# Hybrid transformer block: mLSTM, differential attention, squared-ReLU MLP with Winograd-style products

A Trainium2 kernel in Tile, and a series of changes to it. Each change is traced through the code, then its result is given.

The kernel normalises the input, projects it with split high and low F32R operands (`mm3` adds three matmuls per product), and passes it through an mLSTM branch and a differential attention branch. Attention runs as a software pipeline over 32 items: a full turn issues logits for one item and later stages for earlier items, and `att_turn` transposes every finished group of four into a tile `mix[half][NH + h]`. Generators such as `output_gates` and the first half's `out_product` wait in `pending`, and `step()` resumes them between attention turns at the rate held in `rate`. `out_product` multiplies the eight `mix` tiles of a half by `w_o`, adds the slice of `xT` and stores the sum in `y_dram`. The feed-forward part is a table of timed calls made with `when`; it forms block products, squares the ReLU, parks results in `g_dram` and reads them back for the second product.

## The inputs

The reference program's inputs, by name, type and shape:

~~~text
x: float32 [1, 1024, 1024]
norm1_g: float32 [1, 1024]
w_in: float32 [1, 1024, 3600]
conv_w: float32 [1, 5, 1024]
conv_b: float32 [1, 1024]
gate_b: float32 [1, 4, 4]
mlstm_norm_g: float32 [1, 512]
q_norm_g: float32 [1, 64]
k_norm_g: float32 [1, 64]
lambdas: float32 [1, 4, 64]
diff_norm_g: float32 [1, 512]
rel_bias: float32 [32, 4]
w_out: float32 [1, 1024, 1024]
norm2_g: float32 [1, 1024]
w_ff1: float32 [1, 1024, 4096]
w_ff2: float32 [1, 4096, 1024]
~~~

## The kernel

This version passes the check below. Parts that the changes do not touch are left out, as marked.

~~~python
import math
from contextlib import ExitStack, nullcontext
import concourse.bass as bass
import concourse.tile as tile
from concourse import mybir
from concourse._compat import with_exitstack
from concourse.masks import make_identity
F32 = mybir.dt.float32
F32R = mybir.dt.float32r
AF = mybir.ActivationFunctionType
ALU = mybir.AluOpType
PSUM = bass.MemoryType.PSUM
P = 128
S = 1024
D = 1024
KT = D // P
NC = S // P
NH = 4
HB = 512
EPS = 1e-6
LAM_INIT = 0.8 - 0.6 * math.exp(-0.3 * 0)
BIG = 1e30
N_FF = 32
N_PAIR = N_FF // 2
N_FIRST = 6
NTOE = 1408
V_G1 = 0
V_CW = 8
V_CB = 48
V_MG = 56
V_DG = 60
V_G2 = 64
V_QG = 72
V_KG = 73
V_GI = 74
V_GF = 75
V_LM = 76
V_N = V_LM + 256
@with_exitstack
def hybrid_block_kernel(ctx: ExitStack, tc: tile.TileContext, xT, w_v, w_kg, w_c, w_va, w_qa, w_o, w_1, w_2, vec, rel, onehot, outT):
    nc = tc.nc
    const = ctx.enter_context(tc.tile_pool(reuse_waits="tile", name="const", bufs=1))
# ... lines 43 to 55 left out
    ident = const.tile([P, P], F32, name="ident")
    make_identity(nc, ident)
    ones = const.tile([P, P], F32, name="ones")
    nc.gpsimd.memset(ones, 1.0)
    vecs = const.tile([P, V_N], F32, name="vecs")
    nc.sync.dma_start(vecs[:, 0:V_CW], vec[:, 0:V_CW])
    def vcol(i, n=1):
        return vecs[:, i : i + n]
    cst = const.tile([P, 32], F32, name="cst")
# ... lines 65 to 67 left out
    mhalf = const.tile([P, 16], F32, name="mhalf")
    nc.gpsimd.memset(mhalf, -0.5)
    def rsqrt(out, x, n):
        return nc.gpsimd.tensor_tensor(out, x, mhalf[:, 0:n], op=ALU.pow)
    mg, dg, g2, nqk, lms, nlam = (cst[:, a:b] for a, b in ((4, 8), (8, 12), (12, 20), (20, 21), (22, 24), (24, 25)))
# ... lines 73 to 85 left out
    decb = const.tile([P, 64], F32, name="decb")
    ucol = const.tile([P, 64], F32, name="ucol")
    wcol = const.tile([P, 64], F32, name="wcol")
    fcol = const.tile([P, 64], F32, name="fcol")
    actx = ExitStack()
    apool = actx.enter_context(tc.tile_pool(reuse_waits="tile", name="apool", bufs=1))
    hhi = [apool.tile([P, S], F32R, name=f"hhi{k}") for k in range(KT)]
    hlo = [apool.tile([P, S], F32R, name=f"hlo{k}") for k in range(KT)]
    rb = apool.tile([P, S], F32, name="rb")
    rcol = apool.tile([P, NC], F32, name="rcol")
    def split_tiles(pool, tag, bufs, raw_pool, raw_bufs, lo_eng, name, width=1024):
        raw = raw_pool.tile([P, width], F32, tag="raw", name=f"raw_{name}", bufs=raw_bufs)
        hi = pool.tile([P, width], F32R, tag=f"{tag}h", name=f"hi_{name}", bufs=bufs)
        lo = pool.tile([P, width], F32R, tag=f"{tag}l", name=f"lo_{name}", bufs=bufs)
        def load(src, at, n):
            sl = slice(at, at + n)
            nc.sync.dma_start(raw[:, sl], src[:, sl])
            with issued():
                nc.scalar.activation(hi[:, sl], raw[:, sl], AF.Copy)
            lo_eng.tensor_tensor(lo[:, sl], raw[:, sl], hi[:, sl].bitcast(F32), op=ALU.subtract)
        return hi, lo, load
    def split(pool, src, tag, raw_pool, bufs, raw_bufs, lo_eng, name):
        hi, lo, load = split_tiles(pool, tag, bufs, raw_pool, raw_bufs, lo_eng, name)
        load(src, 0, 1024)
        return hi, lo
    latest = [None]
    copied, earlier = [None], []
    def act(*args, **kw):
        copied[0] = nc.scalar.activation(*args, **kw).ins
    def issued():
        i = earlier[-4] if len(earlier) >= 4 else None
        return tc.issue_after(i) if i is not None else nullcontext()
    loaded = [None]
    def mm3(out, ahi, alo, bhi, blo, start, stop):
        nc.tensor.matmul(out, ahi, bhi, start=start, stop=False)
        nc.tensor.matmul(out, ahi, blo, start=False, stop=False)
        latest[0] = nc.tensor.matmul(out, alo, bhi, start=False, stop=stop).ins
    w2ctx, wctx = ExitStack(), ExitStack()
    wpools = [(w2ctx.enter_context(tc.tile_pool(reuse_waits="tile", name="wpool2", bufs=1)), 2)]
    wpools.append((wctx.enter_context(tc.tile_pool(reuse_waits="tile", name="wpool3", bufs=1)), 3))
    wturn = [0]
    def wstage(name, lo_eng):
        pool, bufs = wpools[0 if len(wpools) == 1 or wturn[0] % 5 < 2 else 1]
        wturn[0] += 1
        return split_tiles(pool, "w", bufs, wpools[0][0], 2, lo_eng, name, 1056)
    def wsplit(src, name, lo_eng=None, n=1024):
        hi, lo, load = wstage(name, lo_eng or nc.gpsimd)
        load(src, 0, n)
        return hi[:, 0:n], lo[:, 0:n]
    gctx = ExitStack()
    gp = gctx.enter_context(tc.tile_pool(reuse_waits="tile", name="gates", bufs=1, side="right"))
    kgctx = ExitStack()
    kgp = kgctx.enter_context(tc.tile_pool(reuse_waits="tile", name="kgp", bufs=1, side="right"))
    sctx = ExitStack()
    stp = sctx.enter_context(tc.tile_pool(reuse_waits="tile", name="start", bufs=2, side="right"))
    with tc.tile_pool(reuse_waits="tile", name="ps0", bufs=8, space=PSUM) as ps0:
        acc = stp.tile([P, S], F32, name="acc", bufs=1)
        pv = [ps0.tile([P, HB], F32, tag="pv", name=f"pv{t}") for t in range(NC)]
        for _ in range(12):
            nc.tensor.matmul(pv[0][:, 0:P], ones, ones, start=True, stop=True)
        for k in range(KT):
            parts = (4, 2)[k] if k < 2 else 1
            n = S // parts
            xt = stp.tile([P, S], F32, tag="xt", name=f"xt{k}", bufs=3)
# ... lines 150 to 166 left out
            else:
                sq = stp.tile([P, S], F32, tag="sq", name=f"sq{k}")
# ... lines 169 to 185 left out
        vr = [stp.tile([P, S], F32, tag="xt" if i < 3 else "sq", name=f"vr{i}", bufs=3 if i < 3 else 2) for i in range(4)]
# ... lines 187 to 193 left out
    psM = mctx.enter_context(tc.tile_pool(reuse_waits="tile", name="psM", bufs=2, space=PSUM))
    psctxA = ExitStack()
    psA = psctxA.enter_context(tc.tile_pool(reuse_waits="tile", name="psA", bufs=2, space=PSUM))
    pending = []
    rate = [1, 1]
    def step():
        rate[1] += rate[0]
        n = int(rate[1])
        rate[1] -= n
        with tc.issue_after(latest[0]):
            while n > 0 and pending:
                try:
                    next(pending[0])
                    n -= 1
                except StopIteration:
                    pending.pop(0)
    def drain():
        while pending:
            step()
    def proj(src, name):
        earlier.append(copied[0])
        whi, wlo = wsplit(src, name)
        p = psA.tile([P, S], F32, tag="pj", name=f"pj_{name}")
        for half in range(2):
            sl = slice(half * HB, (half + 1) * HB)
            for k in range(KT):
                kk = slice(k * P, (k + 1) * P)
                mm3(p[:, sl], whi[:, kk], wlo[:, kk], hhi[k][:, sl], hlo[k][:, sl], k == 0, k == KT - 1)
                if k % 4 == 3:
                    step()
        return p
    def head_norm(pool, src, z, t, name):
        zt = z
        nc.scalar.activation(zt.rearrange("p (a b) -> p a b", a=src.shape[1]), src, AF.Copy, scale=rcol[:, t : t + 1])
        sq = pool.tile([P, 8, 64], F32, tag="zsq", name=f"zsq{name}{t}", bufs=2)
        nc.scalar.activation(sq.rearrange("p a b -> p (a b)"), zt, AF.Square)
        ss = pool.tile([P, 8], F32, tag="zss", name=f"zss{name}{t}", bufs=2)
# ... lines 231 to 238 left out
    def norm_end():
        if ends:
            ends.pop()()
    def head_turn(pool, tag, bufs, z, g, is_q):
# ... lines 243 to 246 left out
        for h in range(NH):
            p = psM.tile([P, HB], F32, tag="sA", name=f"pz{is_q}{g}{h}")
            for t in range(4):
                nc.tensor.transpose(p[:, t * P : (t + 1) * P], z[:, t, h * P : (h + 1) * P], ident)
            zz = pool.tile([P, 2, HB], F32, tag=tag, name=f"zz{is_q}{g}{h}", bufs=bufs).bitcast(F32R)
# ... lines 252 to 269 left out
    def distance_bias():
        rt = kgp.tile([32, 32], F32, name="rt")
        nc.gpsimd.memset(rt, 0.0)
        nc.sync.dma_start(rt[:, 0:NH], rel)
        rts = kgp.tile([32, 2, 32], F32R, name="rts")
# ... lines 275 to 277 left out
        for i in range(4):
            sl = slice(i * HB, (i + 1) * HB)
            oh = kgp.tile([32, HB], F32R, tag="oh", name=f"oh{i}", bufs=3)
            nc.gpsimd.dma_start(oh, onehot[:, sl])
            bt = kgp.tile([NH, HB], F32, tag="bt", name=f"bt{i}", bufs=2)
            pb = psM.tile([P, HB], F32, tag="sA", name=f"pbt{i}")
# ... lines 284 to 288 left out
    def first_norms():
        pc = psM.tile([P, HB], F32, tag="sA", name="prc")
        for t in range(NC):
            nc.tensor.matmul(pc[:, t : t + 1], acc[:, t * P : (t + 1) * P], ones[:, 0:1], start=True, stop=True)
        nc.vector.tensor_scalar(rcol, pc[:, 0:NC], 1.0 / D, EPS, op0=ALU.mult, op1=ALU.add)
        rsqrt(rcol, rcol, NC)
        for t in range(NC):
            nc.vector.tensor_scalar(vr[t], vr[t], rcol[:, t : t + 1], None, op0=ALU.mult)
            nc.scalar.dma_start(vm_dram[t], vr[t])
        sctx.close()
    wkg = [wsplit(w_kg[i], f"kg{i}", n=1056) for i in range(4)]
    wkg = [[a.rearrange("p (i j n) -> p i j n", i=2, j=2) for a in w] for w in wkg]
    gt = gp.tile([P, 2, 8, NC], F32, name="gt")
    z1 = gp.tile([P, 4, HB], F32, name="z1")
    zs = [kgp.tile([P, 4, HB], F32, tag="z", name=f"z{i}", bufs=2) for i in range(2)]
    pkg = {}
    for t in range(NC):
        if t < NC - 1:
            ts = (t,) if t < NC - 2 else (t, t + 1)
            for a in ts:
                pkg[a] = psA.tile([P, 2, HB], F32, tag="pj", name=f"pkg{a}")
# ... lines 310 to 323 left out
        if t == 1:
            for i in range(2):
                pb = psM.tile([P, HB], F32, tag="sA", name=f"prb{i}")
# ... lines 327 to 334 left out
    def gates():
        pt = psM.tile([P, HB], F32, tag="sA", name="pgt")
        for i in range(2):
            nc.tensor.transpose(pt[0:64, i * P : (i + 1) * P], gt[:, i].rearrange("p r c -> p (r c)"), ident)
        it = gp.tile([64, P], F32, name="it")
        ft = gp.tile([64, P], F32, name="ft")
        nc.vector.tensor_scalar(it, pt[0:64, 0:P], vecs[0:64, V_GI : V_GI + 1], None, op0=ALU.add)
        nc.vector.tensor_scalar(ft, pt[0:64, P : 2 * P], vecs[0:64, V_GF : V_GF + 1], None, op0=ALU.add)
        w = gp.tile([64, P], F32, name="w")
        nc.scalar.activation(w, ft, AF.Abs)
        nc.scalar.activation(w, w, AF.Exp, scale=-1.0)
        u1 = gp.tile([64, P], F32, name="u1")
        nc.vector.tensor_scalar(u1, w, 1.0, None, op0=ALU.add)
        l1 = gp.tile([64, P], F32, name="l1")
        nc.scalar.activation(l1, u1, AF.Ln)
        e1 = gp.tile([64, P], F32, name="e1")
# ... lines 351 to 359 left out
        b = gp.tile([64, P], F32, name="b")
        cm = gp.tile([64, P], F32, name="cm")
# ... lines 362 to 370 left out
        tails = gp.tile([64, 2], F32, name="tails")
# ... lines 372 to 376 left out
        er = [gp.tile([1, 72], F32, name=f"er{i}") for i in range(2)]
        pe = psM.tile([P, HB], F32, tag="sA", name="pe")
# ... lines 379 to 386 left out
        mo = gp.tile([1, 72], F32, name="mo")
# ... lines 388 to 391 left out
        mprow = gp.tile([1, 64], F32, name="mprow")
# ... lines 393 to 399 left out
        pm = psM.tile([P, HB], F32, tag="sA", name="pm")
        nc.tensor.matmul(pm[0:64, 0:1], mprow, one11, start=True, stop=True)
        mp = gp.tile([64, 1], F32, name="mp")
# ... lines 403 to 409 left out
        nml = gp.tile([64, 1], F32, name="nml")
        for (rows, _), at in zip(dirs, (P - 1, 0)):
            nc.vector.tensor_scalar(nml[rows, :], mt[rows, at : at + 1], -1.0, None, op0=ALU.mult)
        dec = gp.tile([64, 1], F32, name="dec")
# ... lines 414 to 421 left out
        pt = psM.tile([P, HB], F32, tag="sA", name="pt")
# ... lines 423 to 426 left out
    def row_block(src, name, lo_eng, done):
        w = [wsplit(src[i], f"{name}{i}", lo_eng) for i in range(4)]
        for tp in range(NC // 2):
            p = psA.tile([P, S], F32, tag="pj", name=f"p{name}{tp}")
# ... lines 431 to 447 left out
    zs.append(kgp.tile([P, 4, HB], F32, tag="z", name="z2", bufs=2))
    def qa_done(t, p):
        head_norm(kgp, p[:, None, :], (zs[2] if t < 4 else z1)[:, t % 4], t, "q")
        if t == 4:
            pending.append(distance_bias())
            pending.append(head_turn(kgp, "zz", 3, zs[2], 0, True))
# ... lines 454 to 459 left out
    mpool = mpctx.enter_context(tc.tile_pool(reuse_waits="tile", name="mpool", bufs=1, side="right"))
    pending.append(head_turn(mpool, "qs", 2, z1, 1, True))
    pad = mpool.tile([P, S + 4], F32, name="pad")
    nc.gpsimd.memset(pad[:, 0:2], 0.0)
    nc.gpsimd.memset(pad[:, S + 2 : S + 4], 0.0)
    def conv(c, tag):
        p = pj0 if c == 0 else proj(w_c[c], f"c{c}")
        xp = pad
        nc.vector.tensor_tensor(xp[:, 2 : S + 2], p, rb, op=ALU.mult)
        y = mpool.tile([P, S], F32, tag=tag, name=f"{tag}{c}", bufs=2)
        cw = V_CW + 5 * c
        nc.scalar.activation(y, xp[:, 0:S], AF.Identity, bias=vcol(V_CB + c), scale=vcol(cw))
        for j in range(1, 5):
            nc.vector.scalar_tensor_tensor(y, xp[:, j : j + S], vcol(cw + j), y, op0=ALU.mult, op1=ALU.add)
        nc.scalar.activation(y, y, AF.Silu)
        return y
    turns = []
    def mlstm(h, q, k):
        va = mpool.tile([P, NC, 129], F32, tag="va", name=f"va{h}", bufs=2)
        nc.gpsimd.memset(va[:, :, 128:129], 1.0)
        nc.sync.dma_start(va[:, :, 0:128], vm_dram[:, :, h * P : (h + 1) * P].rearrange("c p v -> p c v"))
        st = mpool.tile([P, NC, 2, 129], F32, tag="st", name=f"st{h}")
        idx = lambda d, c: d * 32 + h * 8 + c
        kts = []
        for g in range(2):
            pk = psM.tile([P, HB], F32, tag="sA", name=f"pk{h}{g}")
# ... lines 486 to 488 left out
            kt = mpool.tile([P, HB], F32, tag="kt", name=f"kt{h}{g}", bufs=2)
# ... lines 490 to 492 left out
        for g in range(2):
            for i in range(4):
                c = 4 * g + i
                d0, d1 = (0 if c < NC - 1 else 1), (2 if c > 0 else 1)
                wv = mpool.tile([P, 2, 129], F32, tag="wv", name=f"wv{h}{c}", bufs=4)
# ... lines 498 to 501 left out
                pd = psM.tile([P, 2, 129], F32, tag="tot", name=f"pd{h}{c}")
# ... lines 503 to 522 left out
        for g in range(2):
            e = mpool.tile([P, 2, HB], F32, tag="e", name=f"e{h}{g}", bufs=2)
            qs = mpool.tile([P, 2, HB], F32, tag="qs", name=f"qs{h}{g}", bufs=2)
# ... lines 526 to 542 left out
            ps = psM.tile([P, HB], F32, tag="sA", name=f"ps{h}{g}")
# ... lines 544 to 555 left out
        for g in range(2):
            e, qs = es[g]
            to = mpool.tile([P, 4, 2, 129], F32, tag="to", name=f"to{h}{g}", bufs=2)
            for i in range(4):
                c = 4 * g + i
                sl = slice(i * P, (i + 1) * P)
                pt = psM.tile([P, 2, 129], F32, tag="tot", name=f"tot{h}{c}")
# ... lines 563 to 570 left out
            nd = mpool.tile([P, 16], F32, tag="nd", name=f"nd{h}{g}", bufs=2)
# ... lines 572 to 589 left out
    def mlstm_turn(h, tos):
        for g in range(2):
            to = tos[g]
            po = psM.tile([P, HB], F32, tag="sA", name=f"po{h}{g}")
            for i in range(4):
                nc.tensor.transpose(po[:, i * P : (i + 1) * P], to[:, i, 0, 0:128], ident)
            mf = mpool.tile([P, HB], F32, tag="kt", name=f"mf{h}{g}", bufs=2)
            act(mf, po, AF.Copy, scale=mg[:, h : h + 1])
            nc.scalar.dma_start(mf_dram[h][g], mf)
            yield
# ... lines 600 to 604 left out
    def va_done(t, p):
        vt = z1[:, t % 4]
        nc.scalar.activation(vt, p, AF.Copy, scale=rcol[:, t : t + 1])
        nc.scalar.dma_start(va_dram[t], vt)
# ... lines 609 to 619 left out
    tpool = bctx.enter_context(tc.tile_pool(reuse_waits="tile", name="tpool", bufs=1, side="right"))
    mix = [[None] * KT for _ in range(2)]
    mix[0][NH:] = [tpool.tile([P, 2, HB], F32R, name=f"mix0{NH + h}") for h in range(NH)]
    spctx = ExitStack()
    spool = spctx.enter_context(tc.tile_pool(reuse_waits="tile", name="spool", bufs=1))
    psctx = ExitStack()
    psB = psctx.enter_context(tc.tile_pool(reuse_waits="tile", name="psB", bufs=1, space=PSUM))
    for tag, bufs in (("pl", 2), ("pav", 1), ("pw", 1)):
        psB.tile([P, S if tag == "pl" else HB], F32, tag=tag, name=f"{tag}_first", bufs=bufs)
    def output_gates():
        for h in range(NH):
            whi, wlo = wsplit(w_c[8 + h], f"o{h}", nc.vector if h < 2 else nc.gpsimd)
            for g in range(2):
                sl = slice(g * HB, (g + 1) * HB)
                p = psB.tile([P, HB], F32, tag="pw", name=f"po{h}{g}")
# ... lines 635 to 639 left out
                mf = spool.tile([P, HB], F32, tag="mf", name=f"mfo{h}{g}")
                loaded[0] = nc.sync.dma_start(mf, mf_dram[h][g]).ins
                so = spool.tile([P, HB], F32, tag="so", name=f"so{h}{g}")
# ... lines 643 to 645 left out
                mm = spool.tile([P, 2, HB], F32R, tag="mm", name=f"mm{h}{g}")
# ... lines 647 to 660 left out
    def att_load(it):
        h, half, hd = it.h, it.half, it.head
        hd.q = tpool.tile([P, 2, 2, HB], F32R, tag="q", name=f"q{half}{h}", bufs=2)
        for r in range(2):
            nc.gpsimd.dma_start(hd.q[r * 64 : r * 64 + 64], q_dram[h][half])
        hd.kk = tpool.tile([P, 2, S], F32R, tag="kk", name=f"kk{half}{h}", bufs=2)
        for g in range(2):
            nc.gpsimd.dma_start(
                hd.kk[:, :, g * HB : (g + 1) * HB], k_dram[h][g].rearrange("i p m t -> (i p) m t")
            )
        hd.toe = tpool.tile([P, NTOE], F32, tag="toe", name=f"toe{half}{h}", bufs=2)
        first = h * 2048 + 128 * (4 - 4 * half)
        nc.sync.dma_start(hd.toe, bass.AP(tensor=bt_dram.tensor, offset=bt_dram.offset + first, ap=[[1, P], [1, NTOE]]))
        hd.v = tpool.tile([P, NC, P], F32, tag="v", name=f"v{half}{h}", bufs=2)
        nc.sync.dma_start(hd.v, va_dram[:, :, h * P : (h + 1) * P].rearrange("c p v -> p c v"))
    def att_logits(it):
        h, qi, qb, hd = it.h, it.qi, it.qb, it.head
        it.sm = sm = tpool.tile([P, 8], F32, tag="sm", name=f"sm{qb}{h}", bufs=4)
        it.l = []
        for m in range(2):
            pl = psB.tile([P, S], F32, tag="pl", name=f"pl{qb}{h}{m}", bufs=2)
            for i in range(2):
                for kh in range(2):
                    sl = slice(kh * HB, (kh + 1) * HB)
                    nc.tensor.matmul(
                        pl[:, sl], hd.q[:, m, i, qi * P : (qi + 1) * P], hd.kk[:, m, sl], start=i == 0, stop=i == 1
                    )
            lt = tpool.tile([P, S], F32, tag=f"l{m}", name=f"l{qb}{h}{m}", bufs=3)
            off = 128 * (3 - qi)
            nc.vector.tensor_tensor_reduce(
                lt, pl, hd.toe[:, off : off + S], 1.0, 3.0e38, ALU.add, ALU.min, sm[:, m : m + 1]
            )
            nc.scalar.activation(lt, lt, AF.Exp, bias=sm[:, m : m + 1], scale=-1.0, accum_out=sm[:, 2 + m : 3 + m])
            it.l.append(lt)
    def att_weights(it):
        h, qb, sm = it.h, it.qb, it.sm
        s0, s1, rc = sm[:, 2:3], sm[:, 3:4], sm[:, 4:5]
        nc.vector.reciprocal(rc, s1)
        nc.vector.tensor_scalar(rc, rc, s0, nlam, op0=ALU.mult, op1=ALU.mult)
        a = it.l[0]
        nc.vector.scalar_tensor_tensor(a, it.l[1], rc, a, op0=ALU.mult, op1=ALU.add)
        it.ats = []
        for j2 in range(2):
            pa = psB.tile([P, HB], F32, tag="pa", name=f"pa{qb}{h}{j2}", bufs=2)
            for j in range(4):
                nc.tensor.transpose(pa[:, j * P : (j + 1) * P], a[:, (4 * j2 + j) * P : (4 * j2 + j + 1) * P], ident)
            at = tpool.tile([P, HB], F32, tag="at", name=f"at{qb}{h}{j2}", bufs=4)
            if j2 == 0:
                nc.vector.tensor_copy(at, pa)
            else:
                nc.scalar.activation(at, pa, AF.Copy)
            it.ats.append(at)
    def att_product(it):
        h, qb, sm = it.h, it.qb, it.sm
        s0 = sm[:, 2:3]
        pav = psB.tile([P, HB], F32, tag="pav", name=f"pav{qb}{h}")
        for c in range(NC):
            at = it.ats[c // 4][:, (c % 4) * P : (c % 4 + 1) * P]
            nc.tensor.matmul(pav[:, 0:P], at, it.head.v[:, c], start=c == 0, stop=c == NC - 1)
        it.on = tpool.tile([P, P], F32, tag="on", name=f"on{qb}{h}", bufs=6)
        nc.scalar.activation(it.on, pav[:, 0:P], AF.Square, accum_out=sm[:, 5:6])
        nc.gpsimd.tensor_scalar(sm[:, 6:7], s0, s0, P * EPS, op0=ALU.mult, op1=ALU.mult)
        nc.gpsimd.tensor_tensor(sm[:, 7:8], sm[:, 5:6], sm[:, 6:7], op=ALU.add)
        rsqrt(sm[:, 7:8], sm[:, 7:8], 1)
        nc.vector.tensor_scalar(it.on, pav[:, 0:P], sm[:, 7:8], None, op0=ALU.mult)
    def att_turn(items):
        h, half = items[0].h, items[0].half
        po = psB.tile([P, HB], F32, tag="pav", name=f"pt{half}{h}")
        for it in items:
            nc.tensor.transpose(po[:, it.qi * P : (it.qi + 1) * P], it.on, ident)
        pr = po.rearrange("p (b t) -> p b t", t=P)[:, :, ::-1]
        mv = mix[half][NH + h].rearrange("p i (b t) -> p i b t", t=P)
        nc.scalar.activation(mv[:, 0], pr, AF.Copy, scale=dg[:, h : h + 1])
        nc.vector.scalar_tensor_tensor(
            mv[:, 1], pr, dg[:, h : h + 1], mv[:, 0].bitcast(F32), op0=ALU.mult, op1=ALU.subtract
        )
    def load_mix(half):
        for h in range(NH):
            mix[half][h] = opool.tile([P, 2, HB], F32R, tag=f"mix{h}", name=f"mix{half}{h}")
            nc.gpsimd.dma_start(mix[half][h], mx_dram[h][half])
    r2, acc = {}, {}
    def out_product(half, psum):
        sl = slice(half * HB, (half + 1) * HB)
        acc[half] = opool.tile([P, HB], F32, tag="yacc", name=f"yacc{half}")
        order = (0, 1, 2, 3, 4, 5, 6, 7) if half == 0 else (4, 5, 6, 0, 1, 2, 3, 7)
        ps, ws = {}, {}
        def load(n):
            if n < KT:
                ws[n] = split(opool, w_o[n], "wo", opool, 3, 2, nc.gpsimd if half == 0 else nc.vector, f"wo{half}{n}")
        def part(n, first, end):
            if first == 0:
                if half == 1:
                    load(n)
                else:
                    load(n + 2)
                    nc.sync.dma_start(y[half][n], xT[n][:, sl])
                ps[n] = psum(n)
            (whi, wlo), p = ws[n], ps[n]
            for j in range(first, end):
                k = order[j]
                kt = slice(k * P, (k + 1) * P)
                mm3(p, whi[:, kt], wlo[:, kt], mix[half][k][:, 0], mix[half][k][:, 1], j == 0, j == KT - 1)
        if half == 0:
            load(0)
            load(1)
            yield
        else:
            part(0, 0, KT - 1)
            part(1, 0, KT // 2)
            yield
            part(1, KT // 2, KT - 1)
        for n in range(KT):
            if half == 1 and n < 2:
                part(n, KT - 1, KT)
            else:
                part(n, 0, KT // 2)
                yield
                part(n, KT // 2, KT)
            p = ps[n]
            yt = y[half][n]
            if half == 1:
                nc.sync.dma_start(yt, xT[n][:, sl])
            nc.vector.tensor_tensor(yt, p, yt, op=ALU.add)
            if n == 0:
                nc.scalar.activation(acc[half], yt, AF.Square)
            else:
                sq = opool.tile([P, HB], F32, tag="ysq", name=f"ysq{half}{n}", bufs=1)
                nc.scalar.activation(sq, yt, AF.Square)
                nc.vector.tensor_tensor(acc[half], acc[half], sq, op=ALU.add)
            nc.scalar.dma_start(y_dram[half][n], yt)
            yield
    def row_norms(half):
        pc = psF.tile([P, HB], F32, tag="q2", name=f"pr2{half}")
        for t in range(4):
            nc.tensor.matmul(pc[:, t : t + 1], acc[half][:, t * P : (t + 1) * P], ones[:, 0:1], start=True, stop=True)
        rc = mpool2.tile([P, 4], F32, tag="rc", name=f"rc2{half}")
        nc.vector.tensor_scalar(rc, pc[:, 0:4], D * EPS, None, op0=ALU.add)
        rsqrt(rc, rc, 4)
        yield
        p = psF.tile([P, HB], F32, tag="q3", name=f"pb2{half}")
        for t in range(4):
            nc.tensor.matmul(p[:, t * P : (t + 1) * P], rc[:, t : t + 1].to_broadcast([P, P]), ident, start=True, stop=True)
        r2[half] = mpool2.tile([P, HB], F32, tag=("v", "w")[half], name=f"r2{half}")
        nc.vector.tensor_copy(r2[half], p)
    att_load(items[0])
    pending.append(output_gates())
    rate[0] = 1
    for _ in range(5):
        step()
    rate[0] = 0.8
    for n in range(35):
        if n < 32:
            att_logits(items[n])
        if n > 2:
            att_product(items[n - 3])
        if n % 4 == 1 and n + 3 < 32:
            with tc.issue_after(loaded[0]):
                att_load(items[n + 3])
        if n % 4 == 3 and n > 3:
            att_turn(items[n - 7 : n - 3])
        if n == 14:
# ... lines 822 to 825 left out
            ypool = ctx.enter_context(tc.tile_pool(reuse_waits="tile", name="ypool", bufs=1))
            yq = [[ypool.tile([P, 2, HB], F32, tag=f"y0_{j}", name=f"y0_{j}") for j in range(KT // 2)]]
            y = [[yq[0][n // 2][:, n % 2] for n in range(KT)]]
            cctx = ExitStack()
            opool = cctx.enter_context(tc.tile_pool(reuse_waits="tile", name="opool", bufs=1))
            mix[1][NH:] = [opool.tile([P, 2, HB], F32R, name=f"mix1{NH + h}") for h in range(NH)]
            load_mix(0)
            work = out_product(0, lambda n: psB.tile([P, HB], F32, tag="pw", name=f"pw0{n}"))
            next(work)
        if n == 18:
            rate[0] = 1
            pending.append(work)
        step()
        if 1 < n < 34:
            att_weights(items[n - 2])
    drain()
    load_mix(1)
    def psum1(n):
        if n < 2:
            return psB.tile([P, HB], F32, tag=("pw", "pa")[n], name=f"pw1{n}", bufs=n + 1)
        return psF.tile([P, HB], F32, tag=f"q{4 + n % 4}", name=f"pw1{n}")
    work = out_product(1, psum1)
    next(work)
    att_turn(items[28:32])
    bctx.close()
    mctx2, fctx = ExitStack(), ExitStack()
    mpool2 = mctx2.enter_context(tc.tile_pool(reuse_waits="tile", name="mpool2", bufs=1, side="right"))
    y1pool = mctx2.enter_context(tc.tile_pool(reuse_waits="tile", name="y1pool", bufs=1, side="right"))
    xctx = ExitStack()
    xpool = xctx.enter_context(tc.tile_pool(reuse_waits="tile", name="xpool", bufs=1, side="right"))
    yq.append([y1pool.tile([P, 2, HB], F32, tag=f"y1_{j}", name=f"y1_{j}") for j in range(KT // 2)])
    y.append([yq[1][n // 2][:, n % 2] for n in range(KT)])
    def parts(pool, name, shape, tag=None, bufs=1):
        return [pool.tile(shape, F32R, tag=f"{tag or name}{x}", name=f"{name}{x}", bufs=bufs) for x in "hl"]
    def cut_hi(dst, src, idx=slice(None)):
        nc.scalar.activation(dst[0][idx], src, AF.Copy)
    def cut_lo(dst, src, idx=slice(None)):
        nc.vector.tensor_tensor(dst[1][idx], src, dst[0][idx].bitcast(F32), op=ALU.subtract)
    def cut(*args):
        cut_hi(*args)
        cut_lo(*args)
# ... lines 867 to 871 left out
    def load_e(c, again=False):
        raw_e[c] = mpool2.tile([P, 2, HB], F32, tag="re", name=f"re{c}{'b' if again else ''}", bufs=2)
        nc.sync.dma_start(raw_e[c].rearrange("p a b -> p (a b)"), w_1[2 * c])
    def load_o(c):
        if c % 2 == 0:
            raw_o[c] = mpool2.tile([P, 2, HB], F32, tag="ro", name=f"ro{c}")
        else:
            raw_o[c] = ypool.tile([P, 2, HB], F32, tag="y0_0", name=f"ro{c}")
        nc.sync.dma_start(raw_o[c].rearrange("p a b -> p (a b)"), w_1[2 * c + 1])
    def w_a(c):
        return (*wa, wb, we)[c] if c < 4 else wa[c % 2]
    def normed(l, j):
        for n in (2 * j, 2 * j + 1):
            nc.vector.scalar_tensor_tensor(y[l][n], y[l][n], g2[:, n : n + 1], r2[l], op0=ALU.mult, op1=ALU.mult)
    def block(k, l):
        return [yq[l][2 * k], yq[l][2 * k + 1]]
    def x_part(i, src, j):
        return xf[i], src[j], (slice(None), slice(2 * j, 2 * j + 2))
    load_e(0)
    load_e(1)
    next(work)
    psctx.close()
    psF = ctx.enter_context(tc.tile_pool(reuse_waits="tile", name="psF", bufs=1, space=PSUM))
    norms = row_norms(0)
    next(norms)
    for n, _ in enumerate(work):
        if n == 1:
            next(norms, None)
        if 2 <= n < 6:
            j = n - 2
            normed(0, j)
            cut(*x_part(1 + j // 2, block(j // 2, 0), j % 2))
        if 5 <= n < 9:
            cut(w_a(n - 5), raw_e[n - 5])
            if n < 7:
                load_e(n - 3)
    cctx.close()
    x2pool = fctx.enter_context(tc.tile_pool(reuse_waits="tile", name="x2pool", bufs=1))
# ... lines 910 to 913 left out
    def when(t, f, *args):
        table.append((t, len(table), f, args))
    bank = {}
    def product(p, wf, wi, i, start, stop):
        for k in range(4):
            kt = slice(k * P, (k + 1) * P)
            wh, wl = (x[wi][:, kt] for x in wf)
            xh, xl = (x[:, k] for x in xf[i])
            go = start and k == 0
            nc.tensor.matmul(p, wh, xh, start=go, stop=False, skip_group_check=True)
            nc.tensor.matmul(p, wh, xl, start=False, stop=False, skip_group_check=True)
            nc.tensor.matmul(p, wl, xh, start=False, stop=stop and k == 3, skip_group_check=True)
    def psum(c, x):
        q = 4 * (c % 2) + x
        if x == 0 and c < N_FIRST:
            q = (0, 1, 4, 5, 6, 7)[c]
        bank[c, x] = psF.tile([P, HB], F32, tag=f"q{q}", name=f"m{c}_{x}")
        return bank[c, x]
    at = lambda i: (slice(None), i)
    ops = {
# ... lines 934 to 936 left out
        5: lambda c: product(psum(c, 2), we, at(1), 5, True, True),
        7: lambda c: product(psum(c, 3), we, at(0), 7, True, True),
        3: lambda c: product(bank[c, 2], wb, at(1), 3, False, True),
        4: lambda c: product(bank[c, 3], wd[c % 2], at(slice(None)), 4, False, True),
    }
    ends_at, begin = {}, {}
    for c in range(N_FIRST):
        when(max(2 * c - 1, 0), ops[1], c)
        ends_at[1, c] = max(2 * c, 1)
        t = min(2 * c + 2, 2 * N_FIRST - 1)
        when(t, ops[2], c)
        ends_at[2, c] = t + 1
    t = 2 * N_FIRST
    for c in range(N_PAIR):
        begin[c] = t
        for i in (6, 5, 7, 3, 4) if c < N_FIRST else (1, 6, 5, 7, 2, 3, 4):
            when(t, ops[i], c)
            t += 1
            ends_at[i, c] = t
    begin[N_PAIR] = T2 = t
    t1, tv, tw, sq1, sq2, gs1, gs2 = {}, {}, {}, {}, {}, {}, {}
    sub, add = ALU.subtract, ALU.add
    def mlp_tile(tag, c, bufs=1):
        return mpool2.tile([P, HB], F32, tag=tag, name=f"{tag}_{c}", bufs=bufs)
    def store(i, c, src):
        nc.sync.dma_start(g_dram[i - 1][c // 2][c % 2], src)
    def relu2(t, src=None):
        nc.scalar.activation(t, t if src is None else src, AF.Relu)
        nc.scalar.activation(t, t, AF.Square)
    def keep1(c):
        t1[c] = mlp_tile("x1", c, 2)
        nc.scalar.activation(t1[c], bank[c, 0], AF.Copy)
    def first_sq1(c):
        sq1[c] = mlp_tile("v", f"s{c}")[:, None]
        relu2(sq1[c][:, 0], bank[c, 0])
    def new_sq1(c):
        sq1[c] = y1pool.tile([P, 2, HB], F32, tag="y1_0", name=f"sq1_{c}")
    def s11(c):
        new_sq1(c)
        relu2(sq1[c][:, 0], bank[c, 0])
    def again_x1(c):
        t1[c] = mlp_tile("x1", f"b{c}", 2)
        nc.sync.dma_start(t1[c], x_dram[c])
    def again_s11(c):
        new_sq1(c)
        nc.sync.dma_start(sq1[c][:, 0], g_dram[0][c // 2][c % 2])
    def make_v(c):
        tv[c] = mlp_tile("v", c)
        nc.vector.tensor_tensor(tv[c], bank[c, 1], t1[c], op=sub)
    def make_w(c):
        tw[c] = mlp_tile("w", c)
        nc.vector.tensor_tensor(tw[c], tv[c], bank[c, 2], op=sub)
    def c22(c):
        sq2[c] = y1pool.tile([P, 2, HB], F32, tag="y1_1", name=f"sq2_{c}")
        nc.vector.tensor_tensor(sq2[c][:, 1], tw[c], bank[c, 3], op=sub)
    def c12(c):
        nc.vector.tensor_tensor(sq1[c][:, 1], bank[c, 2], tv[c], op=sub)
    def c21(c):
        nc.vector.tensor_tensor(sq2[c][:, 0], tv[c], bank[c, 3], op=sub)
    def sums1(c):
        gs1[c] = y1pool.tile([P, 2, HB], F32, tag="y1_2", name=f"gs1_{c}")
        nc.vector.tensor_tensor(gs1[c][:, 0], sq2[c][:, 1], sq1[c][:, 1], op=sub)
        nc.vector.tensor_tensor(gs1[c][:, 1], sq1[c][:, 0], sq1[c][:, 1], op=sub)
    def sums2(c):
        gs2[c] = y1pool.tile([P, 2, HB], F32, tag="y1_3", name=f"gs2_{c}")
        nc.vector.tensor_tensor(gs2[c][:, 0], sq2[c][:, 1], gs1[c][:, 1], op=add)
    def sums3(c):
        nc.vector.tensor_tensor(gs2[c][:, 1], gs2[c][:, 0], sq2[c][:, 0], op=sub)
    for c in range(N_PAIR):
        e = {i: ends_at[i, c] + 0.01 for i in ops}
        when(e[1], keep1, c)
        if c < N_FIRST:
            when(e[1] + 0.6, lambda c: nc.sync.dma_start(x_dram[c], t1[c]), c)
            when(e[2], first_sq1, c)
            when(e[2] + 0.9, lambda c: store(1, c, sq1[c][:, 0]), c)
            when(begin[c] - (0.6 if c > 0 else 2), again_x1, c)
            when(begin[c] + 1.2, again_s11, c)
        else:
            when(e[2], s11, c)
            when(e[2] + 0.9, lambda c: store(1, c, sq1[c][:, 0]), c)
# ... lines 1017 to 1019 left out
        when(e[7] + 0.3, lambda c: relu2(sq2[c][:, 1]), c)
        when(e[7] + 1.1, lambda c: store(3, c, sq2[c][:, 1]), c)
        when(e[3], c12, c)
        when(e[3] + 0.3, lambda c: relu2(sq1[c][:, 1]), c)
        when(e[4], c21, c)
        when(e[4] + 0.3, lambda c: relu2(sq2[c][:, 0]), c)
        when(e[4] + 0.28, sums1, c)
        when(e[4] + 0.8, sums2, c)
        when(e[4] + 1.3 if c + 1 < N_FIRST else e[4] + 1.4, sums3, c)
        for d, i, f in ((0.9, 7, lambda c: gs1[c][:, 0]), (0.95, 5, lambda c: gs1[c][:, 1]), (1.0, 2, lambda c: sq2[c][:, 0]),
                        (1.3, 6, lambda c: gs2[c][:, 0]), (1.9, 4, lambda c: gs2[c][:, 1])):
            when(e[4] + d, lambda c, i, f: store(i, c, f(c)), c, i, f)
    def sum_s(c):
        nc.vector.tensor_tensor(raw_o[c][:, 1], raw_o[c][:, 0], raw_o[c][:, 1], op=add)
    def sum_7(c):
        nc.vector.tensor_tensor(raw_o[c][:, 0], raw_o[c][:, 0], raw_e[c][:, 0], op=add)
    def sum_u(c):
        nc.vector.tensor_tensor(raw_e[c][:, 0], raw_e[c][:, 0], raw_o[c][:, 1], op=add)
    def sum_3(c):
        nc.vector.tensor_tensor(raw_e[c][:, 1], raw_e[c][:, 1], raw_e[c][:, 0], op=add)
    parts_of = {
        "a": lambda c: (w_a(c), raw_e[c]),
        "d": lambda c: (wd[c % 2], raw_o[c][:, 1]),
        "u": lambda c: (wb, raw_e[c][:, 0], at(0)),
        "3": lambda c: (wb, raw_e[c][:, 1], at(1)),
        "e": lambda c: (we, raw_o[c]),
    }
    def when_cut(hi, lo, x, c):
        when(hi, lambda: cut_hi(*parts_of[x](c)))
        when(lo, lambda: cut_lo(*parts_of[x](c)))
    def when_sum(t, f, c):
        when(t, f, c)
    for n in range(1, N_PAIR):
# ... lines 1053 to 1071 left out
        else:
# ... lines 1073 to 1079 left out
            when_cut(b + 7.5, b + 8.1, "3", n)
        if n >= N_FIRST:
            when_cut(b + 1.5, b + 2.1, "a", n)
        if n + 2 < N_PAIR:
            when(begin[n] + (0.95 if n == 1 else -0.4 if n <= N_FIRST else 1.2), load_e, n + 2, n + 2 < N_FIRST)
            when(begin[n] + (0.95 if n == 1 else -0.8), load_o, n + 2)
    b11, b21, b12, b22 = block(0, 0), block(1, 0), block(0, 1), block(1, 1)
    def diff(out, a, b, op, j):
        nc.vector.tensor_tensor(out[j], a[j], b[j], op=op)
    norms = row_norms(1)
    when(1.0, next, norms)
    when(2.0, next, norms, None)
    for j, t in enumerate((2.4, 3.6, 4.1, 4.6)):
        when(t, normed, 1, j)
    when(0.1, load_e, 4)
    when(0.2, load_o, 0)
    when_cut(3.0, 3.2, "a", 4)
    when(3.1, load_e, 5)
    when_cut(5.0, 5.15, "a", 5)
    when(5.0, load_e, 0, True)
    when(7.0, load_e, 1, True)
    def when_x(hi, lo, i, src, j):
        when(hi, lambda: cut_hi(*x_part(i, src, j)))
        when(lo, lambda: cut_lo(*x_part(i, src, j)))
# ... lines 1104 to 1122 left out
    when(11.4, load_o, 1)
    when(12.5, load_o, 2)
    when(13.2, load_e, 2, True)
    NJ = N_PAIR // 2
    steps = [(i, j) for i in (1, 6, 2, 5, 7, 3, 4) for j in range(NJ)]
    step_at = {ij: T2 + 2 * s for s, ij in enumerate(steps)}
    za, zs, zd, zt = [None] * NJ, [None] * NJ, [None] * NJ, {}
    zpools = {}
    def open_za():
        xctx.close()
        zpools["a"] = mctx2.enter_context(tc.tile_pool(reuse_waits="tile", name="zapool", bufs=1, side="right"))
    def open_z():
        fctx.close()
        zpools["z"] = ctx.enter_context(tc.tile_pool(reuse_waits="tile", name="zpool", bufs=1))
    when(ends_at[2, N_PAIR - 1], open_za)
    when(T2, open_z)
    def z_tile(name, tag, bufs=1, pool="z"):
        return zpools[pool].tile([P, 2, HB], F32, tag=tag, name=name, bufs=bufs)
    def z_load(t, j, row, col):
        f = 4 * j + col
        nc.sync.dma_start(t, w_2[f : f + 3 : 2, :, row * HB : (row + 1) * HB].rearrange("c p n -> p c n"))
        return t
    def load_za(j):
        za[j] = z_load(z_tile(f"za{j}", f"za{j}", pool="a"), j, 0, 0)
    def load_zs(j):
        zs[j] = z_load(z_tile(f"zs{j}", f"zs{j}"), j, 1, 0)
    def load_zd(j):
        zd[j] = z_load(z_tile(f"zd{j}", f"zd{j}"), j, 1, 1)
    def load_zt(i, j):
        zt[i, j] = z_load(z_tile(f"zt{i}_{j}", "zt", 3), j, 0, 1)
    def z_add(t, a, b):
        nc.vector.tensor_tensor(t[0], a[0], b[0], op=add)
    def z_seven(j):
        zt[7, j] = z_tile(f"zt7_{j}", "zt", 3)
        nc.vector.tensor_tensor(zt[7, j], za[j], zd[j], op=sub)
# ... lines 1158 to 1164 left out
    def fetch(s):
        i, j = steps[s]
        graw[s] = ypool.tile([P, 2, HB], F32, tag=f"y0_{(s + 1) % 4}", name=f"g{i}_{j}")
        nc.sync.dma_start(graw[s], g_dram[i - 1][j].rearrange("c p t -> p c t"))
    def g_part(s):
        return (wb, we)[s % 2], graw[s]
    def z_part(s):
        i, j = steps[s]
        return wa[s % 2], zsrc[i](j) if i in zsrc else zt[i, j]
    banks = {}
    def z_step(s):
        i, j = steps[s]
        x = 4 * (i in (6, 5, 3))
        if i in (1, 6, 5, 7) and j == 0:
            for n in range(4):
                banks[x + n] = psF.tile([P, HB], F32, tag=f"q{x + n}", name=f"z{i}_{n}")
# ... lines 1181 to 1194 left out
    def y1_half(n, name):
        return y1pool.tile([P, HB], F32, tag=name, name=name)
    def residual(k, l, n):
        res[k, l, n] = zpools["z"].tile([P, HB], F32, tag="res", name=f"res{k}{l}_{n}", bufs=4)
        nc.sync.dma_start(res[k, l, n], y_dram[l][4 * k + n])
    def out(k, l, n, src):
        nc.sync.dma_start(outT[4 * k + n][:, l * HB : (l + 1) * HB], src)
    zx, zv = {}, {}
    def room(d, n, name, tag):
        if n % 2 == 0:
            t = y1pool.tile([P, 2, HB], F32, tag=f"y1_{tag + n // 2}", name=f"{name}{n}")
            d[n], d[n + 1] = t[:, 0], t[:, 1]
# ... lines 1207 to 1229 left out
    for s, (i, j) in enumerate(steps):
        t = T2 + 2 * s
        b = t - 2 if s > 0 else t - 1.2
        when(t, z_step, s)
# ... lines 1234 to 1239 left out
        when(max(t - 6.5 - 0.5 * (s < 8), T2 - 1.95 + 0.02 * s), fetch, s)
        if i == 1:
            when(max(t - 6.4, T2 - 1.94 + 0.02 * s), load_za, j)
            when(T2 + 2 * j + 3.2, load_zs, j)
            when(T2 + 2 * j + 8.2, load_zd, j)
        if i == 6:
            when(b - 0.6, lambda j: nc.vector.tensor_tensor(zs[j], zs[j], zd[j], op=add), j)
        if i in (2, 3):
            when(t - 6.4, load_zt, i, j)
        if i in wanted and 0 <= j - wanted[i][2] < 4:
            when(t + 0.2, residual, *wanted[i][:2], j - wanted[i][2])
        if i == 4 and 3 <= j < 7:
            when(t + 0.3, lambda n: nc.gpsimd.tensor_tensor(zv[n], zv[n], res[1, 0, n], op=add), j - 3)
        if j == NJ - 1:
# ... lines 1254 to 1261 left out
def _onehot():
    import numpy as np
    first = [1, 2, 3, 4, 5, 6, 7, 8, 12, 16, 23, 32, 46, 64, 91]
    o = np.zeros((32, 2048), np.float32)
    for i in range(2047):
        d = i - 1023
        n = sum(abs(d) >= f for f in first)
        o[n + (16 if d > 0 else 0), i] = -1.0
    return o
def kernel(x, norm1_g, w_in, conv_w, conv_b, gate_b, mlstm_norm_g, q_norm_g, k_norm_g, lambdas,
# ... lines 1272 to 1276 left out
    def ctile(m):
        n = m.shape[1] // P
        return np.ascontiguousarray(m.reshape(-1, P, n, P).transpose(2, 1, 0, 3)).reshape(n, P, -1)
    def block(m):
        return np.ascontiguousarray(m.reshape(4, 2, P, 512).transpose(0, 2, 1, 3)).reshape(4, P, 1024)
# ... lines 1282 to 1293 left out
    vec[:, V_QG] = np.tile(np.asarray(q_norm_g)[0], 2)
    vec[:, V_KG] = np.tile(np.asarray(k_norm_g)[0], 2)
# ... lines 1296 to 1315 left out
    for name, a in ins.items():
        arrays[f"in_{name}_dram"] = a
        args.append(nc.dram_tensor(f"in_{name}_dram", a.shape, mybir.dt.from_np(a.dtype), kind="ExternalInput").ap())
    out = nc.dram_tensor("out_0_dram", (KT, P, S), F32, kind="ExternalOutput").ap()
# ... lines 1320 to 1325 left out
~~~

## The check

Each version is built for the chip and then run in the instruction-level simulator with its race detector on. The run must end, and the outputs must be finite and agree with the reference within bounds. A version can fail by a data race (a PSUM bank conflict among them), a semaphore race, a deadlock, NaN or inf, wrong values, a read of memory that it has not written, or a refusal by the build. The simulator fills memory that was never written with NaN and refuses most reads of bytes that still belong to an earlier tile. Tile gives a tile its slot at its first write; tiles of one tag take their slots in the order in which the code first writes them, while other ready work may be reordered; a deadlock over slots is found when the kernel is built.

## Change 1, to the kernel above

~~~diff
--- before.py
+++ after.py
@@ -692,30 +692,27 @@
             )
             nc.scalar.activation(lt, lt, AF.Exp, bias=sm[:, m : m + 1], scale=-1.0, accum_out=sm[:, 2 + m : 3 + m])
             it.l.append(lt)
-    def att_weights(it):
+    def att_values(it):
         h, qb, sm = it.h, it.qb, it.sm
         s0, s1, rc = sm[:, 2:3], sm[:, 3:4], sm[:, 4:5]
         nc.vector.reciprocal(rc, s1)
         nc.vector.tensor_scalar(rc, rc, s0, nlam, op0=ALU.mult, op1=ALU.mult)
         a = it.l[0]
         nc.vector.scalar_tensor_tensor(a, it.l[1], rc, a, op0=ALU.mult, op1=ALU.add)
-        it.ats = []
+        ats = []
         for j2 in range(2):
             pa = psB.tile([P, HB], F32, tag="pa", name=f"pa{qb}{h}{j2}", bufs=2)
             for j in range(4):
                 nc.tensor.transpose(pa[:, j * P : (j + 1) * P], a[:, (4 * j2 + j) * P : (4 * j2 + j + 1) * P], ident)
-            at = tpool.tile([P, HB], F32, tag="at", name=f"at{qb}{h}{j2}", bufs=4)
+            at = tpool.tile([P, HB], F32, tag="at", name=f"at{qb}{h}{j2}", bufs=2)
             if j2 == 0:
                 nc.vector.tensor_copy(at, pa)
             else:
                 nc.scalar.activation(at, pa, AF.Copy)
-            it.ats.append(at)
-    def att_product(it):
-        h, qb, sm = it.h, it.qb, it.sm
-        s0 = sm[:, 2:3]
+            ats.append(at)
         pav = psB.tile([P, HB], F32, tag="pav", name=f"pav{qb}{h}")
         for c in range(NC):
-            at = it.ats[c // 4][:, (c % 4) * P : (c % 4 + 1) * P]
+            at = ats[c // 4][:, (c % 4) * P : (c % 4 + 1) * P]
             nc.tensor.matmul(pav[:, 0:P], at, it.head.v[:, c], start=c == 0, stop=c == NC - 1)
         it.on = tpool.tile([P, P], F32, tag="on", name=f"on{qb}{h}", bufs=6)
         nc.scalar.activation(it.on, pav[:, 0:P], AF.Square, accum_out=sm[:, 5:6])
@@ -753,7 +750,6 @@
                     load(n)
                 else:
                     load(n + 2)
-                    nc.sync.dma_start(y[half][n], xT[n][:, sl])
                 ps[n] = psum(n)
             (whi, wlo), p = ws[n], ps[n]
             for j in range(first, end):
@@ -808,16 +804,14 @@
     for _ in range(5):
         step()
     rate[0] = 0.8
-    for n in range(35):
+    for n in range(34):
         if n < 32:
             att_logits(items[n])
-        if n > 2:
-            att_product(items[n - 3])
         if n % 4 == 1 and n + 3 < 32:
             with tc.issue_after(loaded[0]):
                 att_load(items[n + 3])
-        if n % 4 == 3 and n > 3:
-            att_turn(items[n - 7 : n - 3])
+        if n % 4 == 2 and n > 2:
+            att_turn(items[n - 6 : n - 2])
         if n == 14:
             drain()
             spctx.close()
@@ -832,12 +826,12 @@
             load_mix(0)
             work = out_product(0, lambda n: psB.tile([P, HB], F32, tag="pw", name=f"pw0{n}"))
             next(work)
-        if n == 18:
+        if n == 17:
             rate[0] = 1
             pending.append(work)
         step()
-        if 1 < n < 34:
-            att_weights(items[n - 2])
+        if n > 1:
+            att_values(items[n - 2])
     drain()
     load_mix(1)
     def psum1(n):
~~~

Attention's weights and value product are fused into `att_values` with two `at` buffers, `att_turn` and the start of `out_product(0, ...)` come one turn earlier, and the `xT` load in `part` is removed. Two things are to be checked: whether `att_turn` writes `mix[0][7]` before `part` multiplies by it, and whether each `y[0][n]` holds its slice of `xT` when `tensor_tensor(yt, p, yt)` reads it.

`if n == 17:` puts `work` into `pending` with `rate[0] = 1`, and the remainder kept in `rate[1]` is below one, so each `step()` resumes it once. Turn 17 runs `part(0, 0, KT // 2)`, which reads `mix[0][0]` to `mix[0][3]`. `att_values(items[n - 2])` finishes item 15 at the end of that turn. In turn 18 `att_turn(items[n - 6 : n - 2])` takes `items[12:16]` and writes `mix[0][7]` ahead of the `step()` that runs `part(0, KT // 2, KT)`. The first place holds.

`y[0][n]` is `yq[0][n // 2][:, n % 2]`, a slice of a `ypool` tile. The DMA from `xT` left in `out_product`, `nc.sync.dma_start(yt, xT[n][:, sl])`, stands under `if half == 1:`. For the first half `load` fetches only `w_o`. The first instruction on `y[0][0]` is therefore `nc.vector.tensor_tensor(yt, p, yt, op=ALU.add)`, which is the first write of the tile with tag `y0_0` and also reads it. It reads bytes that this tile has never written, and the check refuses that read.

Verdict: it reads memory that it has not written, or goes out of bounds.

Result: the version read memory that it had not written, or went out of bounds.

~~~text
RuntimeError: Attempt to read data for sbuf tensor y0_0_4318 (id: 442) accessed memory that's potentially conflicting with
  - hhi0_196 (line 92, id: 15)
~~~

## Change 2, to the kernel above

~~~diff
--- before.py
+++ after.py
@@ -747,13 +747,14 @@
         def load(n):
             if n < KT:
                 ws[n] = split(opool, w_o[n], "wo", opool, 3, 2, nc.gpsimd if half == 0 else nc.vector, f"wo{half}{n}")
+                if half == 0:
+                    nc.sync.dma_start(y[half][n], xT[n][:, sl])
         def part(n, first, end):
             if first == 0:
                 if half == 1:
                     load(n)
                 else:
                     load(n + 2)
-                    nc.sync.dma_start(y[half][n], xT[n][:, sl])
                 ps[n] = psum(n)
             (whi, wlo), p = ws[n], ps[n]
             for j in range(first, end):
@@ -832,7 +833,7 @@
             load_mix(0)
             work = out_product(0, lambda n: psB.tile([P, HB], F32, tag="pw", name=f"pw0{n}"))
             next(work)
-        if n == 18:
+        if n == 17:
             rate[0] = 1
             pending.append(work)
         step()
~~~

The `xT` load into `y[half][n]` moves from `part` into `load` for the first half, and `out_product(0, ...)` joins `pending` at turn 17 instead of 18. Two things are to be checked: whether `att_turn` writes `mix[0][7]` before `part` first multiplies by it, and whether every `y[0][n]` is loaded exactly once before the addition that reads it.

`att_turn(items[n - 7 : n - 3])` runs under `n % 4 == 3 and n > 3`, in turns 7, 11, 15, 19 and every fourth turn after that up to 31. Each call writes one `mix[half][NH + h]`, so `mix[0][4]` to `mix[0][7]` need four calls, and the fourth, with `items[12:16]`, belongs to turn 19. `work` was advanced at turn 14 to the yield after `load(1)`. It joins `pending` at turn 17 with `rate[0] = 1`, so every `step()` resumes it at least once. Turn 17 runs `part(0, 0, KT // 2)` with k from 0 to 3. Turn 18 runs `part(0, KT // 2, KT)` with k from 4 to 7, and its last `mm3` reads `mix[0][7]` one turn before the code writes it. There is no earlier write for that matmul to wait for.

For `y[0][n]`, `load(0)` and `load(1)` precede the first yield, `load(n + 2)` covers 2 to 7, and `if n < KT` drops 8 and 9. That is one DMA per slice, each issued before its addition, so this place holds. The matmul on `mix[0][7]` reads memory that was never written.

Verdict: it reads memory that it has not written, or goes out of bounds.

Result: the version read memory that it had not written, or went out of bounds.

~~~text
RuntimeError: Attempt to read data for sbuf tensor mix07_3288 (id: 304) accessed memory that's uninitialized
~~~

## Change 3, to the kernel above

~~~diff
--- before.py
+++ after.py
@@ -692,30 +692,27 @@
             )
             nc.scalar.activation(lt, lt, AF.Exp, bias=sm[:, m : m + 1], scale=-1.0, accum_out=sm[:, 2 + m : 3 + m])
             it.l.append(lt)
-    def att_weights(it):
+    def att_values(it):
         h, qb, sm = it.h, it.qb, it.sm
         s0, s1, rc = sm[:, 2:3], sm[:, 3:4], sm[:, 4:5]
         nc.vector.reciprocal(rc, s1)
         nc.vector.tensor_scalar(rc, rc, s0, nlam, op0=ALU.mult, op1=ALU.mult)
         a = it.l[0]
         nc.vector.scalar_tensor_tensor(a, it.l[1], rc, a, op0=ALU.mult, op1=ALU.add)
-        it.ats = []
+        ats = []
         for j2 in range(2):
             pa = psB.tile([P, HB], F32, tag="pa", name=f"pa{qb}{h}{j2}", bufs=2)
             for j in range(4):
                 nc.tensor.transpose(pa[:, j * P : (j + 1) * P], a[:, (4 * j2 + j) * P : (4 * j2 + j + 1) * P], ident)
-            at = tpool.tile([P, HB], F32, tag="at", name=f"at{qb}{h}{j2}", bufs=4)
+            at = tpool.tile([P, HB], F32, tag="at", name=f"at{qb}{h}{j2}", bufs=2)
             if j2 == 0:
                 nc.vector.tensor_copy(at, pa)
             else:
                 nc.scalar.activation(at, pa, AF.Copy)
-            it.ats.append(at)
-    def att_product(it):
-        h, qb, sm = it.h, it.qb, it.sm
-        s0 = sm[:, 2:3]
+            ats.append(at)
         pav = psB.tile([P, HB], F32, tag="pav", name=f"pav{qb}{h}")
         for c in range(NC):
-            at = it.ats[c // 4][:, (c % 4) * P : (c % 4 + 1) * P]
+            at = ats[c // 4][:, (c % 4) * P : (c % 4 + 1) * P]
             nc.tensor.matmul(pav[:, 0:P], at, it.head.v[:, c], start=c == 0, stop=c == NC - 1)
         it.on = tpool.tile([P, P], F32, tag="on", name=f"on{qb}{h}", bufs=6)
         nc.scalar.activation(it.on, pav[:, 0:P], AF.Square, accum_out=sm[:, 5:6])
@@ -747,13 +744,14 @@
         def load(n):
             if n < KT:
                 ws[n] = split(opool, w_o[n], "wo", opool, 3, 2, nc.gpsimd if half == 0 else nc.vector, f"wo{half}{n}")
+                if half == 0:
+                    nc.sync.dma_start(y[half][n], xT[n][:, sl])
         def part(n, first, end):
             if first == 0:
                 if half == 1:
                     load(n)
                 else:
                     load(n + 2)
-                    nc.sync.dma_start(y[half][n], xT[n][:, sl])
                 ps[n] = psum(n)
             (whi, wlo), p = ws[n], ps[n]
             for j in range(first, end):
@@ -808,16 +806,14 @@
     for _ in range(5):
         step()
     rate[0] = 0.8
-    for n in range(35):
+    for n in range(34):
         if n < 32:
             att_logits(items[n])
-        if n > 2:
-            att_product(items[n - 3])
         if n % 4 == 1 and n + 3 < 32:
             with tc.issue_after(loaded[0]):
                 att_load(items[n + 3])
-        if n % 4 == 3 and n > 3:
-            att_turn(items[n - 7 : n - 3])
+        if n % 4 == 2 and n > 2:
+            att_turn(items[n - 6 : n - 2])
         if n == 14:
             drain()
             spctx.close()
@@ -832,12 +828,12 @@
             load_mix(0)
             work = out_product(0, lambda n: psB.tile([P, HB], F32, tag="pw", name=f"pw0{n}"))
             next(work)
-        if n == 18:
+        if n == 17:
             rate[0] = 1
             pending.append(work)
         step()
-        if 1 < n < 34:
-            att_weights(items[n - 2])
+        if n > 1:
+            att_values(items[n - 2])
     drain()
     load_mix(1)
     def psum1(n):
~~~

Attention's weights and value product are fused into `att_values` with two `at` buffers, `att_turn` and the start of `out_product(0, ...)` come one turn earlier, and the first half's `xT` load moves into `load`. Two things are to be checked: whether every `y[0][n]` is loaded before the addition that reads it, and whether `att_turn` writes `mix[0][7]` before `part` multiplies by it.

`next(work)` at turn 14 runs `load(0)` and `load(1)`, and each now ends with `nc.sync.dma_start(y[half][n], xT[n][:, sl])` when `half == 0`. `part(n, 0, KT // 2)` calls `load(n + 2)`, which covers 2 to 7, and `if n < KT` drops 8 and 9. Each of the eight slices is thus written once, ahead of its `tensor_tensor(yt, p, yt)` in program order, and the tracked write-to-read dependence makes the addition wait. Half 1 keeps its own DMA under `if half == 1:`.

`work` enters `pending` at turn 17 with `rate[0] = 1` and a remainder below one, so each `step()` resumes it once. Turn 17 reads `mix[0][0]` to `mix[0][3]`, and `att_values` then finishes item 15. In turn 18 `att_turn` takes `items[12:16]` and writes `mix[0][7]` before the `step()` that multiplies by indices 4 to 7.

Both `at` tiles of one call are read by that call's eight matmuls, so two slots suffice. Turn 33 handles item 31, ahead of `att_turn(items[28:32])`.

Verdict: it passes the check.

Result: the version passed the check.

## Change 4, to the kernel above

~~~diff
--- before.py
+++ after.py
@@ -738,7 +738,7 @@
         for h in range(NH):
             mix[half][h] = opool.tile([P, 2, HB], F32R, tag=f"mix{h}", name=f"mix{half}{h}")
             nc.gpsimd.dma_start(mix[half][h], mx_dram[h][half])
-    r2, acc = {}, {}
+    r2, acc, rooted = {}, {}, {}
     def out_product(half, psum):
         sl = slice(half * HB, (half + 1) * HB)
         acc[half] = opool.tile([P, HB], F32, tag="yacc", name=f"yacc{half}")
@@ -795,7 +795,7 @@
             nc.tensor.matmul(pc[:, t : t + 1], acc[half][:, t * P : (t + 1) * P], ones[:, 0:1], start=True, stop=True)
         rc = mpool2.tile([P, 4], F32, tag="rc", name=f"rc2{half}")
         nc.vector.tensor_scalar(rc, pc[:, 0:4], D * EPS, None, op0=ALU.add)
-        rsqrt(rc, rc, 4)
+        rooted[half] = rsqrt(rc, rc, 4).ins
         yield
         p = psF.tile([P, HB], F32, tag="q3", name=f"pb2{half}")
         for t in range(4):
@@ -895,16 +895,17 @@
     norms = row_norms(0)
     next(norms)
     for n, _ in enumerate(work):
-        if n == 1:
+        if n == 2:
             next(norms, None)
-        if 2 <= n < 6:
-            j = n - 2
+        if 3 <= n < 7:
+            j = n - 3
             normed(0, j)
             cut(*x_part(1 + j // 2, block(j // 2, 0), j % 2))
-        if 5 <= n < 9:
-            cut(w_a(n - 5), raw_e[n - 5])
-            if n < 7:
-                load_e(n - 3)
+        if 6 <= n < 10:
+            with tc.issue_after(rooted[0]):
+                cut(w_a(n - 6), raw_e[n - 6])
+            if n < 8:
+                load_e(n - 4)
     cctx.close()
     x2pool = fctx.enter_context(tc.tile_pool(reuse_waits="tile", name="x2pool", bufs=1))
     xf |= {i: parts(x2pool, f"x{i}", [P, 4, HB]) for i in (3, 6, 5, 7, 4)}
@@ -949,7 +950,8 @@
     t = 2 * N_FIRST
     for c in range(N_PAIR):
         begin[c] = t
-        for i in (6, 5, 7, 3, 4) if c < N_FIRST else (1, 6, 5, 7, 2, 3, 4):
+        last = (1, 6, 2, 5, 7, 3, 4)
+        for i in (6, 5, 7, 3, 4) if c < N_FIRST else last if c == N_PAIR - 1 else (1, 6, 5, 7, 2, 3, 4):
             when(t, ops[i], c)
             t += 1
             ends_at[i, c] = t
@@ -958,11 +960,13 @@
     sub, add = ALU.subtract, ALU.add
     def mlp_tile(tag, c, bufs=1):
         return mpool2.tile([P, HB], F32, tag=tag, name=f"{tag}_{c}", bufs=bufs)
-    def store(i, c, src):
-        nc.sync.dma_start(g_dram[i - 1][c // 2][c % 2], src)
-    def relu2(t, src=None):
+    def store(i, c, src, eng=nc.sync):
+        eng.dma_start(g_dram[i - 1][c // 2][c % 2], src)
+    def relu2(t, src=None, to=None):
         nc.scalar.activation(t, t if src is None else src, AF.Relu)
         nc.scalar.activation(t, t, AF.Square)
+        if to is not None:
+            store(*to, t, nc.scalar)
     def keep1(c):
         t1[c] = mlp_tile("x1", c, 2)
         nc.scalar.activation(t1[c], bank[c, 0], AF.Copy)
@@ -1008,25 +1012,22 @@
         if c < N_FIRST:
             when(e[1] + 0.6, lambda c: nc.sync.dma_start(x_dram[c], t1[c]), c)
             when(e[2], first_sq1, c)
-            when(e[2] + 0.9, lambda c: store(1, c, sq1[c][:, 0]), c)
             when(begin[c] - (0.6 if c > 0 else 2), again_x1, c)
             when(begin[c] + 1.2, again_s11, c)
         else:
             when(e[2], s11, c)
-            when(e[2] + 0.9, lambda c: store(1, c, sq1[c][:, 0]), c)
         when(e[6], make_v, c)
         when(e[5], make_w, c)
         when(e[7], c22, c)
-        when(e[7] + 0.3, lambda c: relu2(sq2[c][:, 1]), c)
-        when(e[7] + 1.1, lambda c: store(3, c, sq2[c][:, 1]), c)
+        when(e[7] + 0.3, lambda c: relu2(sq2[c][:, 1], to=(3, c)), c)
         when(e[3], c12, c)
         when(e[3] + 0.3, lambda c: relu2(sq1[c][:, 1]), c)
         when(e[4], c21, c)
-        when(e[4] + 0.3, lambda c: relu2(sq2[c][:, 0]), c)
+        when(e[4] + 0.3, lambda c: relu2(sq2[c][:, 0], to=(2, c)), c)
         when(e[4] + 0.28, sums1, c)
         when(e[4] + 0.8, sums2, c)
         when(e[4] + 1.3 if c + 1 < N_FIRST else e[4] + 1.4, sums3, c)
-        for d, i, f in ((0.9, 7, lambda c: gs1[c][:, 0]), (0.95, 5, lambda c: gs1[c][:, 1]), (1.0, 2, lambda c: sq2[c][:, 0]),
+        for d, i, f in ((0.9, 7, lambda c: gs1[c][:, 0]), (0.95, 5, lambda c: gs1[c][:, 1]),
                         (1.3, 6, lambda c: gs2[c][:, 0]), (1.9, 4, lambda c: gs2[c][:, 1])):
             when(e[4] + d, lambda c, i, f: store(i, c, f(c)), c, i, f)
     def sum_s(c):
@@ -1087,8 +1088,8 @@
     def diff(out, a, b, op, j):
         nc.vector.tensor_tensor(out[j], a[j], b[j], op=op)
     norms = row_norms(1)
-    when(1.0, next, norms)
-    when(2.0, next, norms, None)
+    when(0.95, next, norms)
+    when(1.95, next, norms, None)
     for j, t in enumerate((2.4, 3.6, 4.1, 4.6)):
         when(t, normed, 1, j)
     when(0.1, load_e, 4)
@@ -1120,7 +1121,7 @@
     when_cut(10.95, 11.8, "e", 0)
     when(12.3, sum_3, 0)
     when_cut(12.4, 12.7, "3", 0)
-    when(11.4, load_o, 1)
+    when(12.2, load_o, 1)
     when(12.5, load_o, 2)
     when(13.2, load_e, 2, True)
     NJ = N_PAIR // 2
@@ -1229,7 +1230,7 @@
     wanted = {2: (0, 0, 0), 5: (1, 1, 2), 7: (0, 1, 2), 4: (1, 0, 2)}
     for s, (i, j) in enumerate(steps):
         t = T2 + 2 * s
-        b = t - 2 if s > 0 else t - 1.2
+        b = t - 2 if s > 0 else t - 1.7
         when(t, z_step, s)
         when(b + 0.05, lambda s: cut_hi(*g_part(s)), s)
         if i in zsum:
@@ -1237,9 +1238,9 @@
         when(b + 0.5, lambda s: cut_lo(*g_part(s)), s)
         when(b + 0.55, lambda s: cut_hi(*z_part(s)), s)
         when(b + 1.0, lambda s: cut_lo(*z_part(s)), s)
-        when(max(t - 6.5 - 0.5 * (s < 8), T2 - 1.95 + 0.02 * s), fetch, s)
+        when(max(t - 6.5 - 0.5 * (s < 8), T2 - 3.95 + 0.02 * s), fetch, s)
         if i == 1:
-            when(max(t - 6.4, T2 - 1.94 + 0.02 * s), load_za, j)
+            when(max(t - 6.4, T2 - 3.94 + 0.02 * s), load_za, j)
             when(T2 + 2 * j + 3.2, load_zs, j)
             when(T2 + 2 * j + 8.2, load_zd, j)
         if i == 6:
~~~

The change delays the first half's norms and cuts, moves `ops[2]` earlier in the last pair, passes some stores through `relu2`, and retimes `fetch` and `load_za`. Two things are to be checked: whether `g_dram[0]` is written for every pair before `again_s11` and `fetch` read it, and whether `open_za` closes `xctx` after its tiles' last readers and before the first `load_za`.

`store(i, c, src, eng=nc.sync)` writes `g_dram[i - 1]`, so `g_dram[0]` needs a call with i = 1. The diff deletes both lines `when(e[2] + 0.9, lambda c: store(1, c, sq1[c][:, 0]), c)`. `relu2` stores only when `to` is given, and the calls that give it use `to=(3, c)` and `to=(2, c)`. `first_sq1` and `s11` call `relu2(sq1[c][:, 0], bank[c, 0])` without it, and the loop over `d, i, f` stores 7, 5, 6 and 4. Nothing stores index 1. `again_s11` for c = 0 is timed at `begin[0] + 1.2` = 13.2 and copies `g_dram[0][0][0]`, 128 × 512 = 65536 elements of NaN fill, into `sq1[0][:, 0]`. `fetch` would read the same tensor only near T2 = 12 + 6·5 + 10·7 = 112, so `again_s11` meets the fault first.

With `last`, `ops[1]` and `ops[2]` of pair 15 run at 105 and 107, and the other operands lie in `x2pool`. `open_za` is due at `ends_at[2, N_PAIR - 1]` = 108, and the first `load_za` at 112 − 3.94 = 108.06. That place holds, and the NaN comes from `g_dram[0]`.

Verdict: it produces NaN or inf.

Result: the version produced NaN or inf.

~~~text
NonfiniteError: g_dram0_0_112 has 65536 nan elements, 100%
~~~
